# A change to a kernel

A Trainium2 kernel in raw Bass. Each change is traced through the code before it is run; then its result is given, and at the end why.

## The inputs

From the reference program:

~~~python
D_MODEL = 1024
BATCH = 1
SEQ = 256
DEPTH = 2
HEAD_DIM = 64
N_Q_HEADS = 8
N_KV_HEADS = 2
GQA_GROUP = N_Q_HEADS // N_KV_HEADS
ATTN_WIDTH = N_Q_HEADS * HEAD_DIM
KV_WIDTH = N_KV_HEADS * HEAD_DIM
QKV_COLS = ATTN_WIDTH + 2 * KV_WIDTH
CONV_WIDTH = D_MODEL - ATTN_WIDTH
IN_COLS = QKV_COLS + 3 * CONV_WIDTH
D_FF = 2752
BLOCK = 128
WINDOW = 128
N_BUCKETS = 32
MAX_DISTANCE = 128
GRID_W = 64
ROPE_THETA = 10000.0
SHORT_K = 3
HYENA_EMB = 33
HYENA_FILTER_WIDTH = 64
HYENA_MIN_DECAY = math.log(1e-2) / 0.3
HYENA_MAX_DECAY = math.log(1e-2) / 1.5
EPS = 1e-6
NEG_INF = -1e30
N_EVEN = (DEPTH + 1) // 2
N_ODD = DEPTH // 2
N_HEADS = D_MODEL // HEAD_DIM
A_HEADS = N_HEADS // 2
A_BRANCHES = ((128, 1), (512, 4), (2048, 16))
B_HEADS = N_HEADS - A_HEADS
B_Q_RANK = D_MODEL // 4
IDX_HEADS = 8
IDX_DIM = 32
TOPK_MAX = 256
C_HEADS = N_HEADS
C_KV_HEADS = C_HEADS // 8
C_WINDOW = 128
D_FF_2 = 2816
NUM_BUCKETS = 32
MAX_DISTANCE_2 = 2048
N_EVEN_2 = (DEPTH + 1) // 2
def setup_inputs(seed=0):
    out = dict(first_inputs(seed))
    for name, value in second_inputs(seed + 1).items():
        if name != "x":
            out[name + "_2"] = value
    return out
def setup_inputs(seed=0):
    import zlib
    import numpy as np
    out = dict(_drawn_inputs(seed))
    spreads = {}
    factors = {'rel_table': 2.869,
     'a_qk_g': 8.0,
     'a_sink': 8.0,
     'b_conv_b': 5.644,
     'c_qk_g': 8.0,
     'd_conv_b': 3.372,
     'd_f_b1': 3.349,
     'd_f_b2': 3.477,
     'd_f_b3': 3.146,
     'd_f_freq': 4.665,
     'final_g_2': 2.867,
     'hyb_cq_g_2': 4.24,
     'swa_sinks_2': 4.274}
    for name, (base, spread) in spreads.items():
        noise = np.random.default_rng([zlib.crc32(name.encode()), seed]).standard_normal(out[name].shape)
        drawn = base * np.exp(spread * noise) if base else spread * noise
        out[name] = __import__('jax').numpy.asarray(drawn.astype(out[name].dtype))
    for name, factor in factors.items():
        out[name] = (out[name] * factor).astype(out[name].dtype)
    return out
~~~

## The kernel

This version passes the check below. Parts that the changes do not touch are left out, as marked.

~~~python
import math
from contextlib import ExitStack
import numpy as np
import concourse.bass as bass
from concourse import mybir
F32 = mybir.dt.float32
BF16 = mybir.dt.bfloat16
F32R = mybir.dt.float32r
ALU = mybir.AluOpType
ACT = mybir.ActivationFunctionType
AX = mybir.AxisListType
P = 128
D = 1024
KD = D // P
S = 256
TT = S // P
NFF = 22
# ... lines 18 to 25 left out
NPAIR = 3
NDOWN = 3
MODR = 4
AHEAD = 2
# ... lines 30 to 46 stand in the diff
    at, out = 0, {}
    for name, w in widths.items():
# ... lines 49 to 51 left out
PAR_AT, PAR_W = offsets(PAR)
CST_AT, CST_W = offsets(CST)
CST0_AT, CST0_W = offsets(CST0)
STAGES = [("ffn", 66), ("ab", 26), ("ffn", 66), ("ffn", 66), ("cd", 26), ("ffn", 66),
          ("ffn", 66), ("hy", 33), ("ffn", 66), ("ffn", 66), ("sw", 18), ("ffn", 66)]
FIRST = []
# ... lines 58 to 64 left out
def split_groups():
    entry, steps, own, leave = [], {}, {}, {}
    for i, (kind, blocks) in enumerate(STAGES):
        f, after = FIRST[i], FIRST[i] + -(-blocks // 3)
        entry.append([(f, 2)] if kind != "ffn" else [(f + 1, 0), (f + 1, 1)] if i and STAGES[i - 1][0] != "ffn" else [])
# ... lines 70 to 85 stand in the diff
    if _kind == "ffn":
        for _j in range(NFF):
            SPLITS += STEPS[_i, _j]
# ... lines 89 to 94 left out
DOWN_TRIPLES = sorted(DOWN_NO)
def spread(first, last, slots, less=0):
# ... lines 97 to 107 stand in the diff
    pair_end, down_end = {}, {}
    for i, (kind, blocks) in enumerate(STAGES):
        f = FIRST[i]
        for n in range(-(-blocks // 3)):
            pair_end[f + n] = 3 * (f + n) + (2 if kind == "ffn" else 3.2)
# ... lines 113 to 130 left out
PAIRS = {
# ... lines 132 to 150 left out
def build(nc, stream, wmod, par, cst, cst0, xT, crow, out):
    scratch = nc.dram_tensor("bias_rows", (4, 16, 512), F32)
    with ExitStack() as ctx:
        def sb(name, shape, dt=F32):
            return ctx.enter_context(nc.sbuf_tensor(name, shape, dt))
        def sem(name):
            return ctx.enter_context(nc.semaphore(name))
# ... lines 158 to 191 left out
        a_hi = at("a_hi", prob_at, [P, LAG + 1, S], F32R)
        a_lo = at("a_lo", prob_at + 3072, [P, LAG + 1, S], F32R)
        KR = at("KR", KR_at, [P, TT, 512])
        KI = at("KI", KI_at, [P, TT, 512])
        cq_hi = at("cq_hi", KI_at, [P, 2, S], F32R)
        cq_lo = at("cq_lo", KI_at + 2048, [P, 2, S], F32R)
        par_s = at("par_s", par_at, [P, PAR_W])
        cst_s = at("cst_s", cst_at, [P, CST_W])
        condb = at("condb", condb_at, [P, D])
        gu = at("gu", gu_at, [P, 2, 2, S])
        ctx.enter_context(nc.sbuf_tensor("arena", [P, (room[0] - base) // 4], F32))
        macc = sb("macc", [P, 2, KD])
        ones = sb("ones", [P, P])
        modT = sb("modT", [P, NMOD, KD])
        ada = sb("ada", [P, 3, KD])
        sh = sb("sh", [P, 2, KD])
        ng63 = sb("ng63", [P, 48])
        rs = sb("rs", [P, S])
# ... lines 210 to 231 left out
        def mod_slot(g, k):
            if g < 2 and k >= MODR:
                return biasT[:].rearrange("p h c -> p (h c)")[:, 2048 + (k - MODR) * D:2048 + (k - MODR + 1) * D]
            if (6, 4) <= (g, k) < (8, 0):
                return biasT[:].rearrange("p h c -> p (h c)")[:, 4096 + k % 2 * D:4096 + (k % 2 + 1) * D]
            return modw[:, k % MODR, :]
# ... lines 238 to 256 left out
        wide = biasT[:].rearrange("p h c -> p (h c)")
        zc = qb
# ... lines 259 to 266 stand in the diff
        f_sq = f_taps.rearrange("p d t c -> p (d t) c")
        f_sum, f_dif = KI[:], KR[:]
        f_all = qb[:, 2:4, :].rearrange("p k s -> p (k s)")
        sig, act_in = gu[:, :, 0, :], gu[:, :, 1, :]
# ... lines 271 to 280 left out
        acc = ctx.enter_context(nc.psum_tensor("acc", [P, 4 * 512], F32))
        pwv = ctx.enter_context(nc.psum_tensor("pw", [P, (LAG + 1) * 512], F32))
        pw = [pwv[:, i * 512:(i + 1) * 512] for i in range(LAG + 1)]
        pssq = ctx.enter_context(nc.psum_tensor("pssq", [P, 512], F32))
# ... lines 285 to 287 left out
        def pa(name, i=0, w=1, rows=P):
            o, _ = PAR_AT[name]
            return par_s[0:rows, o + i:o + i + w]
# ... lines 291 to 308 left out
        triple_used = sem("triple_used")
        mod_load = [sem(f"mod_load{i}") for i in range(2 * MODR)]
        mod_late = [sem(f"mod_late{i}") for i in range(MODR)]
        mod_used = sem("mod_used")
        cond_in = sem("cond_in")
# ... lines 314 to 317 left out
        mod_done = sem("mod_done")
        par_in, rest_in, cst_in, cst0_in, x_in = sem("par_in"), sem("rest_in"), sem("cst_in"), sem("cst0_in"), sem("x_in")
        ones_set = sem("ones_set")
        tab_step, sums_joined, fg_scaled = sem("tab_step"), sem("sums_joined"), sem("fg_scaled")
        cond_done = sem("cond_done")
# ... lines 323 to 326 left out
        affine_ready, h_hi_ready, h_ready = sem("affine_ready"), sem("h_hi_ready"), sem("h_ready")
        gu_ready, silu_done, gated_ready = sem("gu_ready"), sem("silu_done"), sem("gated_ready")
        a_hi_ready, act_ready = sem("a_hi_ready"), sem("act_ready")
# ... lines 330 to 341 left out
        cq_sq, cq_mm, cq_ready, idx_mm = sem("cq_sq"), sem("cq_mm"), sem("cq_ready"), sem("idx_mm")
        qidx_ready, wqb_mm, relu_done, relu_used, idx_scores = sem("qidx_ready"), sem("wqb_mm"), sem("relu_done"), sem("relu_used"), sem("idx_scores")
# ... lines 344 to 351 stand in the diff
        for i, (kind, _) in enumerate(STAGES):
            if kind == "ffn":
# ... lines 354 to 364 left out
        kinds = [kind for kind, _ in STAGES]
# ... lines 366 to 395 left out
        SW_SPLITS = {p: OWN[STAGE_OF["sw"]][a + 1:b + 1] for p, a, b in ((0, 3, 5), (1, 5, 6), (2, 6, 7), (3, 7, 8), (4, 8, 9),
                                                                         (5, 9, 10), (7, 10, 11), (8, 11, 12))}
# ... lines 398 to 414 stand in the diff
                w = D if half(t) else 2 * D
                sp.dma_start(land_p[:, t % NPAIR].rearrange("p b n -> p (b n)")[:, 0:w], stream[t, :, 0:w]).then_inc(land_load[t % NPAIR], 16)
            def load_down(t):
                n = DOWN_NO[t]
# ... lines 419 to 438 stand in the diff
                        if what == "pair":
                            load_pair(which)
                        else:
                            load_down(which)
                    if i == 0 and n == 10:
                        sp.dma_start(par_s[:, PAR_FIRST:PAR_W], par[:, PAR_FIRST:PAR_W]).then_inc(rest_in, 16)
                        sp.dma_start(oh_s[0:99, :], cst0[0:99, 0:HOT // 2]).then_inc(cst0_in, 16)
                    if i == 0 and n == 15:
                        sp.dma_start(cst_s[:], cst).then_inc(cst_in, 16)
                    if i == 2 and n == 0:
                        sp.wait_ge(ssq_ready, 3)
                        sp.dma_start(late_s, cst0[:, HOT:CST0_W]).then_inc(decay_in, 16)
            for k, n in ((0, 2), (2, 2), (4, 2), (6, 1), (7, 1)):
                sp.wait_ge(affine_ready, KD * 6 + k + n)
                sp.dma_start(out[:, k:k + n, :], h[:, k:k + n, :]).then_inc(out_saved, 16)
            sp.wait_ge(out_saved, 80)
        @block.gpsimd
        def _(pool):
# ... lines 457 to 462 stand in the diff
                pool.wait_ge(tab_step, n)
# ... lines 464 to 471 stand in the diff
            o1, o2 = PAR_AT["ng1"][0], PAR_AT["ng2"][0]
            pool.wait_ge(par_in, 16)
            g.tensor_scalar(par_s[:, o1:o1 + 48], par_s[:, o1:o1 + 48], TWICE, None, ALU.mult).then_inc(gains_set, 1)
            load_mods(2 * KD, 4 * KD)
            pool.wait_ge(rest_in, 16)
            g.tensor_scalar(ng63[:], par_s[:, o2:o2 + 48], ONCE, None, ALU.mult).then_inc(gains_set, 1)
# ... lines 478 to 506 left out
        def _(pe):
            mm = nc.tensor.matmul
            def await_triple(t, blocks=3):
                pe.wait_ge(lo_ready, SPLIT_NO[t, blocks - 1])
            def product(o, lhs, rhs, start, stop):
                mm(o, lhs[0], rhs[0], start=start, stop=False, skip_group_check=True)
                return mm(o, lhs[1], rhs[1], start=False, stop=stop, skip_group_check=True)
            def weights(t, b, i, j, n=P):
                return [r(t, b)[:, i * n + j.start:i * n + j.stop] for r in (hi_block, low_block)]
# ... lines 516 to 557 left out
            def turn_root(n):
                pe.wait_ge(root_ready, ROOT["norm", n])
                for tt in range(TT):
                    m = mm(pssq[:, tt:tt + 1], rs[0:1, tt * P:(tt + 1) * P], ones[0:1, 0:1], start=(tt == 0), stop=True,
                           skip_group_check=True)
# ... lines 563 to 570 left out
            def ffn(i):
                f0, t0 = ffn_no[i] * NFF, FIRST[i]
                def up(j):
                    await_triple(t0 + j, 1)
                    if f0 + j > LAG:
                        pe.wait_ge(act_ready, f0 + j - LAG)
                    if i in RAW and j in (LAG + 1, LAG + 2):
                        pe.wait_ge(raw_scaled, 2 * RAW.index(i) + 2)
                        pe.wait_ge(bias_out, 2 * RAW.index(i) + 2)
                    for b in range(1 if half(t0 + j) else 2):
                        if b:
                            if j == 1 and deferred(i):
# ... lines 583 to 590 stand in the diff
                def up_first(j=0):
                    for k in range(KD):
                        pe.wait_ge(h_ready, KD * i + k + 1)
                        for b in range(2):
                            if k == 0:
                                await_triple(t0 + j, b + 1)
# ... lines 597 to 599 left out
                def up_raw(j):
                    pe.wait_ge(shift_ready, RAW.index(i) + 1)
                    for k in range(KD):
                        pe.wait_ge(raw_ready, KD * RAW.index(i) + k + 1)
                        if (j, k) == (1, 1):
                            sumsq_of_sum(i)
                        for b in range(2):
                            if k == 0:
                                await_triple(t0 + j, b + 1)
# ... lines 609 to 638 stand in the diff
                        m = product(accv[:, k, :], weights(t0 + j, 2, k, slice(0, P)), [a_hi[:, j % (LAG + 1), :], a_lo[:, j % (LAG + 1), :]],
                                    start=(j == 0 and k % 2 == 0), stop=(j == NFF - 1))
                    if k == KD - 1:
                        m.then_inc(triple_used, 1)
                    return m
                for j in range(NFF):
                    if i == 2 and j in LAYER_AT:
# ... lines 646 to 662 stand in the diff
                    else:
                        up(j)
                    for k in range(KD if j >= LAG else 0):
                        down(j - LAG, k)
# ... lines 667 to 716 left out
            def pair_scores(i, kind, p):
                qc, kc, vc, bias, _, oc = PAIRS[kind][p]
# ... lines 719 to 1029 left out
            def mixer_hy(i):
# ... lines 1031 to 1045 left out
                for p in range(11):
# ... lines 1047 to 1062 left out
                    if p == 7:
                        await_evac(23)
# ... lines 1065 to 1072 stand in the diff
                if kind == "ffn":
                    ffn(i)
# ... lines 1075 to 1089 left out
        @block.scalar
        def _(act):
# ... lines 1092 to 1099 stand in the diff
                    act.wait_ge(filt_mm, which + 1)
                    fn(f_rows[0:n, which, :], acc[0:n, which * 512:(which + 1) * 512], ACT.Copy, scale=8.0).then_inc(rows_ready, 1)
            def filter_layer(l):
                act.wait_ge(filt_dve, l + 1)
                fn(fh(l), ft(0), ACT.Sin).then_inc(filt_act, 1)
# ... lines 1105 to 1111 left out
            def root_of(n):
                act.wait_ge(ssq_ready, n + 1)
                inverse_root(("norm", n), rs[:], pssq[:, 0:S], 1.0 / D)
            def root_table():
                nc.scalar.preload_act_table_set("natural_log_exp_and_others")
            def warm(func):
                fn(warmed[:], ones[0:1, 0:1], func)
# ... lines 1119 to 1121 left out
            def squares(n):
                for k in range(KD):
                    square(n, k)
# ... lines 1125 to 1145 left out
            def norm_raw(n):
                root_table()
                for k in range(KD):
                    act.wait_ge(x_updated, KD * (n - 1) + k + 1)
                    fn(raw_hi[:, k, :], x[:, k, :], ACT.Copy, scale=ada[:, 1, k:k + 1]).then_inc(raw_hi_ready, 1)
                    if k % 2:
                        for q in (k - 1, k):
                            fn(sq[:, q, :], x[:, q, :], ACT.Square).then_inc(sq_ready, 1)
                    if k == KD - 3:
                        split_high(LEAVE.get(n - 1, []))
                split_high(ENTRY[n] + STEPS[n, 0][0:2])
                root_of(n)
                warm(ACT.Silu)
                for k in range(KD):
# ... lines 1160 to 1175 stand in the diff
                    return
                if n in RAW:
# ... lines 1178 to 1184 stand in the diff
                    for k in range(KD):
                        square(n, k)
                        if k >= 3 and k % 2:
                            for q in (k - 3, k - 2):
                                fn(h[:, q, :], x[:, q, :], ACT.Copy, scale=pa("fg", q)).then_inc(fg_scaled, 1)
# ... lines 1190 to 1200 left out
            def split_high(group):
                for t, b in group:
                    if t >= NT:
                        continue
                    assert SPLITS[high[0]] == (t, b), (SPLITS[high[0]], t, b)
                    high[0] += 1
                    if b < 2:
                        act.wait_ge(land_load[t % NPAIR], 16 * (t // NPAIR + 1))
                    else:
                        act.wait_ge(down_load[DOWN_NO[t] % NDOWN], 16 * (DOWN_NO[t] // NDOWN + 1))
                    fn(hi_block(t, b), land_block(t, b), ACT.Copy, scale=1.0 / TWICE).then_inc(hi_ready, 1)
            def own_high(i, t, blocks=range(3)):
# ... lines 1213 to 1223 stand in the diff
                elif deferred(i):
                    act.wait_ge(scaled, (f - 4) * NFF + j + 1)
                    fn(sig[:, j % 2, :], sig[:, j % 2, :], ACT.Silu).then_inc(silu_done, 1)
                else:
                    act.wait_ge(gu_ready, f * NFF + j + 1)
                    fn(sig[0:r, j % 2, :], pw[j % (LAG + 1)][0:r, 0:S], ACT.Silu).then_inc(silu_done, 1)
                between = STEPS[i, j][0:1] if smooth(i, j) else []
# ... lines 1231 to 1244 stand in the diff
                if kind == "cd":
                    act.wait_ge(pair_t, g - 1)
                    for a in range(2):
                        for tt in range(TT):
                            q = 2 * a + tt
                            ins = fn(pb_cd[g % 2][:, a, tt, :], (pw[2], pssq)[a][:, tt * S:(tt + 1) * S], ACT.Exp, scale=SCALE,
                                     bias=nb[:, g % 2, q:q + 1], accum_out=dn[:, g % 2, q:q + 1])
# ... lines 1252 to 1460 left out
        def _(dve):
            v = nc.vector
            steps = [0]
            def done(ins):
                steps[0] += 1
                ins.then_inc(dve_step, 1)
                dve.wait_ge(dve_step, steps[0])
# ... lines 1468 to 1486 left out
            def filter_squares():
                dve.wait_ge(filt_act, 4)
                done(v.tensor_tensor(f_sq[:, 0:2, :], f_sq[:, 0:2, :], f_sq[:, 2:4, :], ALU.add))
                v.tensor_tensor(f_all, f_sq[:, 0, :], f_sq[:, 1, :], ALU.add).then_inc(sums_set, 1)
            def filter_spectrum():
                dve.wait_ge(root_ready, ROOT["filter"])
                dve.wait_ge(filt_mm, 13)
                for jt in range(TT):
                    v.tensor_tensor(KR[:, jt, :], acc[:, jt * 512:(jt + 1) * 512], norm_c, ALU.mult)
# ... lines 1496 to 1512 stand in the diff
                for g, k in MOD_AT[i][n] if i in MOD_AT else []:
                    mod_block(g, k)
            def mods_ab(back, b=2):
                for g, k in MOD_AB[back, b]:
                    mod_block(g, k)
            def low_half(n, k):
                dve.wait_ge(h_hi_ready, KD * n + k + 1)
                v.scalar_tensor_tensor(h_lo[:, k, :], x[:, k, :], pa("ng2", (n - 6) * KD + k), h_hi[:, k, :],
                                       ALU.mult, ALU.subtract).then_inc(h_ready, 1)
# ... lines 1522 to 1552 left out
            def scale_shift(n):
                dve.wait_ge(mod_done, 3 * n + 2)
                done(v.scalar_tensor_tensor(ada[:, 0, :], modT[:, 3 * n + 1, :], 1.0, pa("ng1", n * KD, KD), ALU.add, ALU.mult))
                shifts(3 * n)
                twice = modT[:, 3 * n, :].unsqueeze(2).to_broadcast([P, KD, 2])
                v.tensor_scalar(ada[:, 1, :], ada[:, 0, :], ONCE / TWICE, None, ALU.mult)
                done(v.tensor_scalar(raw_shift[:, 0], twice, ONCE, None, ALU.mult))
                v.scalar_tensor_tensor(raw_shift[:, 1], twice, TWICE, raw_shift[:, 0], ALU.mult, ALU.subtract).then_inc(shift_ready, 1)
# ... lines 1561 to 1593 stand in the diff
                    return
                if n in RAW:
# ... lines 1596 to 1602 stand in the diff
                    done(v.scalar_tensor_tensor(ada[:, 0, :], modT[:, 3 * n + 1, :], 1.0, pa("ng1", n * KD, KD), ALU.add, ALU.mult))
                    shifts(3 * n)
                if n == 4:
                    done(join(n, slice(0, 4, 2), slice(4, 6)))
                    done(join(n, slice(0, 4, 2), slice(6, 8)))
                    v.tensor_tensor(sq[:, 0, :], sq[:, 0, :], sq[:, 2, :], ALU.add).then_inc(sum_ready, 1)
# ... lines 1609 to 1620 left out
                    v.scalar_tensor_tensor(h[:, k, :], x[:, k, :], pa("fg", k), rs[:], ALU.mult, ALU.mult).then_inc(affine_ready, 1)
# ... lines 1622 to 1631 left out
            def split_low(group):
                for t, b in group:
                    if t >= NT:
                        continue
                    assert SPLITS[low[0]] == (t, b), (SPLITS[low[0]], t, b)
                    low[0] += 1
                    dve.wait_ge(hi_ready, SPLIT_NO[t, b])
                    hi, fine, rows = hi_block(t, b), low_block(t, b), slice(0, P)
                    if b == 2 and half(t):
                        fine, rows = hi, slice(P // 2, P)
                    v.scalar_tensor_tensor(fine[rows], hi[rows], -ONCE, land_block(t, b)[rows], ALU.mult, ALU.add).then_inc(lo_ready, 1)
# ... lines 1643 to 1703 left out
            def ffn(i):
                f0, t0 = ffn_no[i] * NFF, FIRST[i]
                def gated_raw(j):
                    dve.wait_ge(bias_out, 2 * RAW.index(i) + j + 1)
                    dve.wait_ge(silu_done, f0 + j + 1)
                    dve.wait_ge(triple_used, t0 + j - LAG)
                    v.scalar_tensor_tensor(act_in[:, j, :], act_in[:, j, :], bsb[:, 2 * j + 1:2 * j + 2], sig[:, j, :],
                                           ALU.add, ALU.mult).then_inc(gated_ready, 1)
                    dve.wait_ge(a_hi_ready, f0 + j + 1)
                    v.scalar_tensor_tensor(a_lo[:, j, :], act_in[:, j, :], TWICE, a_hi[:, j, :], ALU.mult, ALU.subtract).then_inc(act_ready, 1)
                    if j == 0:
# ... lines 1715 to 1743 stand in the diff
                    if i == 2 and j in TAP_AT:
                        filter_tap(TAP_AT.index(j))
                    if deferred(i):
                        dve.wait_ge(gu_ready, f0 + j + 1)
                        v.tensor_tensor(gu[:, j % 2], pw[j % (LAG + 1)][:].rearrange("p (b s) -> p b s", b=2),
                                        rs[:].unsqueeze(1).to_broadcast([P, 2, S]), ALU.mult).then_inc(scaled, 1)
# ... lines 1750 to 1788 left out
                    v.scalar_tensor_tensor(backwards(18 + c), proj[:, c, :].rearrange("p (t s) -> p t s", t=TT), pa("aqg", 0),
                                           r[:, c, :].rearrange("p (t s) -> p t s", t=TT), ALU.mult, ALU.mult)
                return v.scalar_tensor_tensor(proj[:, 4, :], proj[:, 4, :], pa("aqg", 1), r[:, 4, :], ALU.mult, ALU.mult)
            def pair_bias(i, kind, p):
                bias, sinks, g = PAIRS[kind][p][3], PAIRS[kind][p][4], pair_no[i] + p
# ... lines 1794 to 1878 left out
                    done(v.scalar_tensor_tensor(ucv[:, c, 1:S], pw[n % 2][:, 0:S - 1], pa("dcw", c), ucv[:, c, 1:S], ALU.mult, ALU.add))
                    v.scalar_tensor_tensor(ucv[:, c, 0:S - 1], pw[n % 2][:, 1:S], pa("dcw", 24 + c), ucv[:, c, 0:S - 1],
                                           ALU.mult, ALU.add).then_inc(conv_evac, 1)
# ... lines 1882 to 1898 left out
                    done(v.scalar_tensor_tensor(u, zc[:, c, :], pa("skip", c), inv_bank[c], ALU.mult, ALU.add))
# ... lines 1900 to 1909 left out
                v.scalar_tensor_tensor(rope_c[:, 0:4, :], proj[:, 0:4, :], pa("cqg", 0),
                                       cs("cos").unsqueeze(1).to_broadcast([P, 4, S]), ALU.mult, ALU.mult)
                v.scalar_tensor_tensor(rope_c[:, 4, :], proj[:, 4, :], pa("cqg", 1), cs("cos"), ALU.mult, ALU.mult)
# ... lines 1913 to 2077 left out
                done(v.tensor_scalar(u, z, pa("bcw", 4 + c), pa("bcb", c), ALU.mult, ALU.add))
                done(v.scalar_tensor_tensor(u[:, 1:S], z[:, 0:S - 1], pa("bcw", c), u[:, 1:S], ALU.mult, ALU.add))
                done(v.scalar_tensor_tensor(u[:, 0:S - 1], z[:, 1:S], pa("bcw", 8 + c), u[:, 0:S - 1], ALU.mult, ALU.add))
# ... lines 2081 to 2083 left out
            def mixer_ab(i):
# ... lines 2085 to 2110 left out
                pair_out(i, "ab", 2)
                own_low(i, t + 6)
# ... lines 2113 to 2125 stand in the diff
                    sinks()
                if kind == "ffn":
                    ffn(i)
                elif kind == "sw":
# ... lines 2130 to 2138 left out
def _constants():
# ... lines 2140 to 2142 left out
    def put(dst, at, name, value):
        o, w = at[name]
        dst[:value.shape[0], o:o + value.shape[1]] = value
# ... lines 2146 to 2177 left out
    both = np.where(rel > 0, 16, 0) + bucket(np.abs(rel), 8, 16, 128 / 8)
# ... lines 2179 to 2198 left out
def _params(a):
    f = np.float32
    par = np.zeros((P, PAR_W), f)
    def put(name, value):
        o, w = PAR_AT[name]
        value = np.asarray(value, f)
        assert value.shape[1] == w, (name, value.shape)
        par[:value.shape[0], o:o + w] = value
    def cols(m):
# ... lines 2208 to 2213 stand in the diff
    put("fg", cols(a["final_g_2"][None]))
    for name, src in (("aqg", "a_qk_g"), ("cqg", "c_qk_g")):
        put(name, np.concatenate([a[src][0].T, a[src][0].T], axis=0))
    put("bcw", cols(a["b_conv_w"][0]))
# ... lines 2218 to 2231 left out
        put(name, np.concatenate([table, table, table, np.ones((3, table.shape[1]), f)], axis=0))
    return par
def _stream(a):
# ... lines 2235 to 2240 left out
    def ffn(t, w1, w3, w2):
# ... lines 2242 to 2258 left out
        return np.take(w.reshape(shape), halves(n), axis=axis).reshape(w.shape)
    order = iter(((0, 0), (0, 1), (1, 0), (1, 1)))
    order2 = iter(((0, 0), (0, 1), (1, 0), (1, 1)))
    for i, (kind, _) in enumerate(STAGES):
# ... lines 2263 to 2268 left out
        if kind in ("ab", "cd"):
            l = 0 if kind == "ab" else 1
            w, wo = a["w_in"][l], a["w_out"][l]
            cols = tiles(np.concatenate([heads(w[:, :512], 1, 8), w[:, 512:]], axis=1))
            parts = [cols[CHUNKS[kind]] if kind in CHUNKS else cols,
                     tiles(np.concatenate([heads(wo[:512], 0, 8), wo[512:]], axis=0))]
        elif kind == "hy":
# ... lines 2276 to 2279 left out
            cols = np.concatenate([tiles(np.concatenate([w[:, :2816]] + [w[:, 2816:2848]] * 4, axis=1)),
# ... lines 2281 to 2291 left out
    return np.ascontiguousarray(blocks.transpose(0, 2, 1, 3)).reshape(NT, P, 3 * D)
def kernel(**inputs):
    import concourse.bacc as bacc
    from concourse.bass_utils import run_bass_kernel_spmd
# ... lines 2296 to 2301 stand in the diff
        crow=np.ascontiguousarray(a["c"].reshape(1, D)),
    )
# ... lines 2304 to 2310 left out
~~~

## The check

Each version is built for the chip and then run in the instruction-level simulator with its race detector on. The run must end, and the outputs must be finite and agree with the reference within bounds. A version can fail by a data race, a semaphore race, a deadlock, NaN or inf, wrong values, a read of memory that it has not written, or a refusal by the build. The simulator fills memory that was never written with NaN and refuses most reads of bytes that still belong to an earlier tile. The race detector takes semaphore waits and drains, with what follows from them, as order. Queue order serves between TensorE's matmuls and transposes, except in the row-tile case below; on another engine it does not order a compute instruction's write after an earlier compute instruction's read, whatever the distance. It also counts as data races, when nothing orders them, two engines on one PSUM bank and 32-partition quadrant, reads included; two matmuls from different row tiles of one tiling mode into one bank and quadrant; and two Pool instructions in which different Q7 cores both read or both write the same 16 partitions, the cores being counted from each operand's start partition. A wait on an engine's compute instruction covers its earlier compute instructions. Most reads of SBUF or PSUM bytes last written under another tensor's name are refused, padding included.

## Change 1, to the kernel above

~~~diff
--- before.py
+++ after.py
@@ -30,17 +30,17 @@
 LAG = 2
 NMOD = 18
 MOD0 = 1
-UNSHIFTED = 3
+FIRST_MODS = 2
 AB_MODS = ((2, 2, 4), (3, 2, 4), (8, 1, 4))
 ONCE, TWICE = 63.0, 64.0
 MAGIC = 1.5 * 2.0 ** 23
 TWO_PI_HI = 6.28125
 TWO_PI_LO = 2 * math.pi - 6.28125
-PAR = dict(bmod=144, ng1=48, ng2=48, fg=8, aqg=2, cqg=2, bcw=12, bcb=4, dcw=36, dcb=12, skip=4,
+PAR = dict(bmod=144, ng1=48, cond=8, ng2=48, fg=8, aqg=2, cqg=2, bcw=12, bcb=4, dcw=36, dcb=12, skip=4,
            hcq=2, sinkA=8, sinkC=16, fw1=64, fw2=64, fw3=64, fw4=1024, fb=3, ff=1, tab1=8, tab2=16)
 CST = dict(ident=128, anti=128, blk=128, rot=128, cos=256, sin=256, C=512, S=512, Ci=512,
            Si=512, causal=512)
-PAR_FIRST = 192
+PAR_FIRST = 200
 CST0 = dict(oh=2048, zT=256, decay=1024)
 HOT = 2048
 def offsets(widths):
@@ -70,16 +70,14 @@
         if kind == "ffn":
             for j in range(NFF):
                 steps[i, j] = [(f + j + 2, b) for b in range(1 if half(f + j + 2) else 2)] + [(f + j, 2)]
-            if i == 0:
-                steps[0, 0] = []
         else:
             own[i] = [(f + 1, 2)] + [(t, b) for t in range(f + 2, after) for b in range(3) if 3 * (t - f) + b < blocks]
             leave[i] = [(after, 0), (after, 1)]
     return entry, steps, own, leave
 ENTRY, STEPS, OWN, LEAVE = split_groups()
 def smooth(i, j):
-    return j >= (UNSHIFTED if i == 0 else 2 if i in RAW else 1 if i >= 6 else 0)
-BEGIN = [(0, 0), (0, 1), (1, 0), (1, 1), (2, 0), (2, 1), (0, 2)]
+    return j >= (2 if i in RAW else 1 if i >= 6 else 0)
+BEGIN = [(0, 0), (0, 1), (1, 0), (1, 1)]
 SPLITS = list(BEGIN)
 for _i, (_kind, _blocks) in enumerate(STAGES):
     SPLITS += ENTRY[_i]
@@ -97,11 +95,10 @@
     blocks = [(g, k) for g in range(first, last) for k in range(KD)][:(last - first) * KD - less]
     cut = [len(blocks) * s // slots for s in range(slots + 1)]
     return [blocks[cut[s]:cut[s + 1]] for s in range(slots)]
-MOD_AT = {0: [[]] * 3 + spread(2, 7, 18, 4) + [[]], 2: [[]] * 3 + spread(8, 12, 17) + [[]] * 2,
+MOD_AT = {0: [[]] + spread(2, 7, 20, 4) + [[]], 2: [[]] * 3 + spread(8, 12, 17) + [[]] * 2,
           3: [[]] * 3 + spread(12, 17, 17) + [[]] * 2, 5: [[]] * 3 + spread(17, 18, 18) + [[]]}
 RAW = (2, 3, 5)
 MOD_FIRST = {min(some[0] for some in MOD_AT[i] if some): i for i in (2, 5)}
-SHIFT0 = {1: [(1, k) for k in range(4)], 2: [(1, k) for k in range(4, KD)]}
 _ab = iter([(6, k) for k in range(4, KD)] + [(7, k) for k in range(KD)])
 MOD_AB = {(back, b): [next(_ab) for _ in range(count)] for back, b, count in AB_MODS}
 def load_groups():
@@ -259,8 +256,8 @@
         neg_sink = sb("neg_sink", [P, 24])
         raw_hi, raw_lo, raw_shift = raw_both[:, 0, :, 0:S], raw_both[:, 1, :, 0:S], raw_both[:, :, :, S:S + 2]
         bsb = sb("bsb", [P, 4])
-        shift0 = sb("shift0", [P, 2, KD, 2], F32R)
-        bias0 = sb("bias0", [P, 2 * UNSHIFTED])
+        condz = sb("condz", [P, KD, 32])
+        mod_rows = (KR, KI)
         spare = proj[:].rearrange("p c s -> p (c s)")
         f_rows = wide[0:16, HOT:2 * HOT].rearrange("h (s j) -> h s j", s=4)
         f_taps = spare[:, 2816:4864].rearrange("p (d t c) -> p d t c", d=2, t=TT)
@@ -344,8 +341,9 @@
         root_ready, ln_done = sem("root_ready"), sem("ln_done")
         raw_hi_ready, raw_ready, shift_ready = sem("raw_hi_ready"), sem("raw_ready"), sem("shift_ready")
         bias_out, raw_scaled = sem("bias_out"), sem("raw_scaled")
-        plain_hi_ready, plain_ready, shift0_ready = sem("plain_hi_ready"), sem("plain_ready"), sem("shift0_ready")
-        bias0_mm, bias0_out = sem("bias0_mm"), sem("bias0_out")
+        shift_set = sem("shift_set")
+        condz_set, condz_ready = sem("condz_set"), sem("condz_ready")
+        mod_taken, mod_copied, mod_turned = sem("mod_taken"), sem("mod_copied"), sem("mod_turned")
         out_saved = sem("out_saved")
         ffn_no, proj_no = {}, {}
         nf = np_ = 0
@@ -398,17 +396,14 @@
         block = ctx.enter_context(nc.Block())
         @block.sync
         def _(sp):
-            sp.dma_start(condb[:], bass.AP(crow.tensor, 0, [[0, P], [1, D]])).then_inc(cond_in, 16)
             def load_mod(g, k):
                 if g:
-                    sp.wait_ge(mod_used, k + 1)
+                    sp.wait_ge(mod_taken, k + 1)
                 sp.dma_start(mod_slot(g, k), wmod[g, k]).then_inc(mod_load[k], 16)
             def load_pair(t):
                 if t >= NPAIR:
                     old = max(i for i in range(NSTAGE) if FIRST[i] <= t - NPAIR)
-                    if t - NPAIR < UNSHIFTED:
-                        sp.wait_ge(bias0_mm, 1 if t == NPAIR else 2)
-                    elif kinds[old] == "ffn":
+                    if kinds[old] == "ffn":
                         sp.wait_ge(gu_ready, ffn_no[old] * NFF + t - NPAIR - FIRST[old] + 1)
                     else:
                         sp.wait_ge(triple_used, t - NPAIR + 1)
@@ -419,20 +414,17 @@
                 if n >= NDOWN:
                     sp.wait_ge(triple_used, DOWN_TRIPLES[n - NDOWN] + 1)
                 sp.dma_start(land_d[:, n % NDOWN], stream[t, :, 2 * D:3 * D]).then_inc(down_load[n % NDOWN], 16)
+            sp.dma_start(par_s[:, 0:PAR_FIRST], par[:, 0:PAR_FIRST]).then_inc(par_in, 16)
+            sp.dma_start(x[:], xT).then_inc(x_in, 16)
+            for k in range(KD):
+                load_mod(0, k)
             load_pair(0)
-            for k in range(2):
-                load_mod(0, k)
-            sp.dma_start(x[:], xT).then_inc(x_in, 16)
-            sp.dma_start(par_s[:, 0:PAR_FIRST], par[:, 0:PAR_FIRST]).then_inc(par_in, 16)
-            for k in range(2, KD):
-                load_mod(0, k)
+            for k in range(KD):
+                load_mod(1, k)
             load_pair(1)
-            for k in range(4):
-                load_mod(1, k)
             load_pair(2)
             load_down(0)
-            for k in range(4, KD):
-                load_mod(1, k)
+            sp.dma_start(condb[:], bass.AP(crow.tensor, 0, [[0, P], [1, D]])).then_inc(cond_in, 16)
             for i, (kind, blocks) in enumerate(STAGES):
                 for n, t in enumerate(range(FIRST[i], AFTER[i])):
                     for what, which in LOADS[i, n]:
@@ -457,6 +449,7 @@
             g = nc.gpsimd
             g.memset(eps_col[:], EPS)
             g.memset(no_sink[:], 3e38).then_inc(no_sink_set, 1)
+            g.memset(condz[:], 0.0).then_inc(condz_set, 1)
             g.memset(ones[:], 1.0).then_inc(ones_set, 1)
             def table_step(n, ins):
                 ins.then_inc(tab_step, 1)
@@ -464,8 +457,11 @@
             def load_mods(first, last):
                 for n in range(first, last):
                     g, k = n // KD, n % KD
-                    held = 2 * MODR if n < 2 * KD + MODR else 2 if 6 * KD + 4 <= n < 8 * KD else MODR
-                    pool.wait_ge(mod_used, n - held + 1)
+                    if n < 2 * KD + MODR:
+                        pool.wait_ge(mod_taken, n - KD + 1)
+                    else:
+                        held = 2 if 6 * KD + 4 <= n < 8 * KD else MODR
+                        pool.wait_ge(mod_used, n - 2 * KD - held + 1)
                     if (g, k) in MOD_FIRST:
                         pool.wait_ge(triple_used, FIRST[MOD_FIRST[g, k]])
                     pool.dma_start(mod_slot(g, k), wmod[g, k]).then_inc(mod_late[k % MODR], 16)
@@ -583,8 +579,6 @@
                                 sumsq_of_sum(i)
                             await_triple(t0 + j, 2)
                         for k in range(KD):
-                            if i == 0 and j == UNSHIFTED and b == 0:
-                                pe.wait_ge(h_ready, k + 1)
                             m = product(pw[j % (LAG + 1)][:, b * S:(b + 1) * S], weights(t0 + j, b, k, slice(0, P)), hidden(k),
                                         start=(b == 0 and k == 0), stop=(k == KD - 1))
                     m.then_inc(gu_ready, 1)
@@ -609,30 +603,10 @@
                             m = product(raw_bank(i, j)[:, b, 0:S + 2], weights(t0 + j, b, k, slice(0, P)), [raw_both[:, h, k, :] for h in range(2)],
                                         start=(k == 0), stop=(k == KD - 1))
                     m.then_inc(gu_ready, 1)
-                def up_plain(j):
-                    for b in range(2):
-                        await_triple(t0 + j, b + 1)
-                        for k in range(KD):
-                            if j == b == 0:
-                                pe.wait_ge(plain_ready, k + 1)
-                            m = product(pw[j][:, b * S:(b + 1) * S], weights(t0 + j, b, k, slice(0, P)), [raw_hi[:, k, :], raw_lo[:, k, :]],
-                                        start=(b == 0 and k == 0), stop=(k == KD - 1))
-                    m.then_inc(gu_ready, 1)
-                def shift0_products(j):
-                    pe.wait_ge(shift0_ready, 1)
-                    for b in range(2):
-                        await_triple(t0 + j, b + 1)
-                        for k in range(KD):
-                            o = 2 * j + b
-                            m = product(pssq[:, S + 2 * o:S + 2 * o + 2] if j == 0 else acc[:, 1536 + 2 * o:1538 + 2 * o], weights(t0 + j, b, k, slice(0, P)), [shift0[:, 0, k, :], shift0[:, 1, k, :]],
-                                        start=(j < 2 and b == 0 and k == 0), stop=(k == KD - 1))
-                    return m
                 def down(j, k):
                     if k == 0:
                         pe.wait_ge(act_ready, f0 + j + 1)
                         await_triple(t0 + j, 3)
-                    if i == j == 0 and k == KD - 2:
-                        pe.wait_ge(bias0_out, 2)
                     if half(t0 + j):
                         m = mm(accv[:, k, :], weights(t0 + j, 2, k, slice(0, P))[0], a_hi[:, j % (LAG + 1), :], start=False, stop=False, skip_group_check=True)
                     else:
@@ -646,17 +620,10 @@
                         filter_layer(LAYER_AT.index(j))
                     if i == 2 and j in TAP_AT:
                         filter_tap(TAP_AT.index(j))
-                    if i == 0 and j < UNSHIFTED:
-                        up_plain(j)
-                        if j == UNSHIFTED - 1:
-                            shift0_products(0).then_inc(bias0_mm, 1)
-                            for later in range(1, UNSHIFTED):
-                                m = shift0_products(later)
-                            m.then_inc(bias0_mm, 1)
-                    elif j < 2 and i in RAW:
+                    if j < 2 and i in RAW:
                         pe.wait_ge(act_ready, f0)
                         up_raw(j)
-                    elif i and j == (2 if i in RAW else 0):
+                    elif j == (2 if i in RAW else 0):
                         if f0:
                             pe.wait_ge(act_ready, f0)
                         up_first(j)
@@ -1065,8 +1032,31 @@
                         await_evac(24)
                     out_part(i, "hy", p)
                 merge_rest(i, "hy")
+            def mod_first(g):
+                for n in range(KD):
+                    pe.wait_ge(mod_load[n], 16 * (g + 1))
+                    h = n // 4
+                    for u in range(2):
+                        kc = n % 4 * 2 + u
+                        q = kc % 4 * 32
+                        m = mm(acc[q:q + 32, (2 * g + h) * 512:(2 * g + h + 1) * 512], condz[:, kc, :],
+                               mod_slot(g, n)[:, u * 512:(u + 1) * 512], start=(kc < 4), stop=(kc >= 4), skip_group_check=True)
+                    m.then_inc(mod_taken, 1)
+            def mod_turn(g):
+                for h in range(2):
+                    pe.wait_ge(mod_copied, 2 * g + h + 1)
+                    for c in range(4):
+                        o = g * KD + 4 * h + c
+                        m = mm(pw[2][:, o:o + 1], mod_rows[g][:, h, c * P:(c + 1) * P], ones[:, 0:1], start=(o == 0), stop=True,
+                               skip_group_check=True)
+                m.then_inc(mod_turned, 1)
             pe.wait_ge(ones_set, 1)
             sumsq(0)
+            pe.wait_ge(condz_ready, 1)
+            mod_first(0)
+            mod_turn(0)
+            mod_first(1)
+            mod_turn(1)
             for i, (kind, blocks) in enumerate(STAGES):
                 if i == 1:
                     sumsq(i)
@@ -1092,8 +1082,9 @@
             fn = nc.scalar.activation
             act.wait_ge(ones_set, 1)
             fn(warmed[:], ones[0:1, 0:1], ACT.Silu)
-            act.wait_ge(cond_in, 16)
-            fn(condb[:], condb[:], ACT.Silu).then_inc(cond_done, 1)
+            act.wait_ge(par_in, 16)
+            act.wait_ge(condz_set, 1)
+            fn(condz[:, :, 0], pa("cond", 0, KD), ACT.Silu).then_inc(condz_ready, 1)
             def bias_rows():
                 act.wait_ge(rest_in, 16)
                 for which, n in enumerate((8, 8, 8, 16)):
@@ -1160,16 +1151,24 @@
                     act.wait_ge(affine_ready, KD * n + k + 1)
                     fn(h_hi[:, k, :], h[:, k, :], ACT.Identity, scale=ONCE / TWICE, bias=sh[:, 0, k:k + 1]).then_inc(h_hi_ready, 1)
                 split_high(STEPS[n, 0][2:])
-            def norm_plain():
+            def mod_rows_out(g):
+                for h in range(2):
+                    act.wait_ge(mod_taken, g * KD + 4 * h + 4)
+                    fn(mod_rows[g][:, h, :], acc[:, (2 * g + h) * 512:(2 * g + h + 1) * 512], ACT.Copy).then_inc(mod_copied, 1)
+            def norm_first():
+                squares(0)
+                root_table()
+                root_of(0)
+                mod_rows_out(0)
+                split_high(BEGIN[0:2])
+                mod_rows_out(1)
+                warm(ACT.Silu)
+                act.wait_ge(shift_set, 2)
                 for k in range(KD):
-                    act.wait_ge(affine_ready, k + 1)
-                    fn(raw_hi[:, k, :], h[:, k, :], ACT.Copy, scale=ONCE / TWICE).then_inc(plain_hi_ready, 1)
-                split_high(BEGIN[2:])
-                warm(ACT.Silu)
-                act.wait_ge(shift0_ready, 1)
-            def hidden_plain(ks):
-                for k in ks:
                     fn(h_hi[:, k, :], h[:, k, :], ACT.Identity, scale=ONCE / TWICE, bias=sh[:, 0, k:k + 1]).then_inc(h_hi_ready, 1)
+                split_high(BEGIN[2:4])
+                act.wait_ge(cond_in, 16)
+                fn(condb[:], condb[:], ACT.Silu).then_inc(cond_done, 1)
             def norm(n):
                 if deferred(n):
                     norm_deferred(n)
@@ -1178,7 +1177,7 @@
                     norm_raw(n)
                     return
                 if n == 0:
-                    norm_plain()
+                    norm_first()
                     return
                 root_table()
                 if n == NSTAGE:
@@ -1213,11 +1212,7 @@
                 split_high([(t, b) for b in blocks if (t, b) in OWN[i]])
             def silu(f, j):
                 r = unit_rows(FIRST[i] + j)
-                if i == 0 and j < UNSHIFTED:
-                    act.wait_ge(gu_ready, j + 1)
-                    act.wait_ge(bias0_out, min(j, 1) + 1)
-                    fn(sig[:, j % 2, :], pw[j][:, 0:S], ACT.Silu, bias=bias0[:, 2 * j:2 * j + 1]).then_inc(silu_done, 1)
-                elif i in RAW and j < 2:
+                if i in RAW and j < 2:
                     act.wait_ge(raw_scaled, 2 * RAW.index(i) + j + 1)
                     act.wait_ge(bias_out, 2 * RAW.index(i) + j + 1)
                     fn(sig[:, j % 2, :], sig[:, j % 2, :], ACT.Silu, bias=bsb[:, 2 * j:2 * j + 1]).then_inc(silu_done, 1)
@@ -1231,14 +1226,8 @@
                 split_high(between)
                 act.wait_ge(gated_ready, f * NFF + j + 1)
                 fn(a_hi[0:r, j % (LAG + 1), :], act_in[0:r, j % 2, :], ACT.Copy, scale=ONCE).then_inc(a_hi_ready, 1)
-                if i == j == 0:
-                    hidden_plain(range(KD))
                 if j or not (deferred(i) or i in RAW):
                     split_high(STEPS[i, j][len(between):])
-            split_high(BEGIN[0:2])
-            squares(0)
-            root_table()
-            root_of(0)
             def pair_exp(i, kind, p):
                 sinks, g = PAIRS[kind][p][4], pair_no[i] + p
                 act.wait_ge(pair_b, g + 1)
@@ -1496,17 +1485,14 @@
                     ins = v.tensor_tensor(KI[:, jt, :], acc[:, (2 + jt) * 512:(3 + jt) * 512], norm_c, ALU.mult)
                 ins.then_inc(spectrum_ready, 1)
             def mod_block(g, k):
-                if g < 2:
-                    dve.wait_ge(mod_load[k], 16 * (g + 1))
-                else:
-                    dve.wait_ge(mod_late[k % MODR], (g - 2) * (16 * KD // MODR) + 16 * (k // MODR + 1))
-                if k == 0 and g >= 2:
+                dve.wait_ge(mod_late[k % MODR], (g - 2) * (16 * KD // MODR) + 16 * (k // MODR + 1))
+                if k == 0:
                     dve.wait_ge(mod_done, g - 1)
                 v.scalar_tensor_tensor(mod_slot(g, k), mod_slot(g, k), 1.0, condb[:], ALU.mult, ALU.mult,
                                        accum_out=macc[:, g % 2, k:k + 1]).then_inc(mod_used, 1)
                 if k == KD - 1:
                     o = PAR_AT["bmod"][0]
-                    dve.wait_ge(mod_used, g * KD + KD)
+                    dve.wait_ge(mod_used, (g - 1) * KD)
                     v.tensor_tensor(modT[:, g, :], macc[:, g % 2, :], par_s[:, o + g * KD:o + (g + 1) * KD],
                                     ALU.add).then_inc(mod_done, 1)
             def mods(i, n):
@@ -1561,33 +1547,31 @@
             def shifts(g):
                 v.tensor_scalar(sh[:, 0, :], modT[:, g, :], ONCE, None, ALU.mult)
                 done(v.tensor_scalar(sh[:, 1, :], modT[:, g, :], TWICE, None, ALU.mult))
-            def norm_plain():
-                dve.wait_ge(mod_done, 1)
+            def mod_total(g):
+                o = PAR_AT["bmod"][0]
+                dve.wait_ge(mod_turned, g + 1)
+                v.tensor_tensor(modT[:, g, :], pw[2][:, g * KD:(g + 1) * KD], par_s[:, o + g * KD:o + (g + 1) * KD],
+                                ALU.add).then_inc(mod_done, 1)
+                dve.wait_ge(mod_done, g + 1)
+            def norm_first():
+                dve.wait_ge(par_in, 16)
+                mod_total(0)
                 dve.wait_ge(gains_set, 1)
                 done(v.scalar_tensor_tensor(ada[:, 0, :], modT[:, 0, :], 1.0, pa("ng1", 0, KD), ALU.add, ALU.mult))
                 dve.wait_ge(root_ready, ROOT["norm", 0])
-                for k in range(KD + 2):
-                    if k < KD:
-                        v.scalar_tensor_tensor(h[:, k, :], x[:, k, :], ada[:, 0, k:k + 1], rs[:], ALU.mult, ALU.mult).then_inc(affine_ready, 1)
-                    if k >= 2:
-                        dve.wait_ge(plain_hi_ready, k - 1)
-                        v.tensor_tensor(raw_lo[:, k - 2, :], h[:, k - 2, :], raw_hi[:, k - 2, :], ALU.subtract).then_inc(plain_ready, 1)
-                split_low(BEGIN[2:4])
-                for g, k in SHIFT0[1]:
-                    mod_block(g, k)
-                split_low(BEGIN[4:6])
-                for g, k in SHIFT0[2]:
-                    mod_block(g, k)
-                dve.wait_ge(mod_done, 2)
-                shifts(1)
-                twice = modT[:, 1, :].unsqueeze(2).to_broadcast([P, KD, 2])
-                done(v.tensor_scalar(shift0[:, 0], twice, ONCE, None, ALU.mult))
-                v.scalar_tensor_tensor(shift0[:, 1], twice, TWICE, shift0[:, 0], ALU.mult, ALU.subtract).then_inc(shift0_ready, 1)
-            def hidden_plain(ks):
-                for k in ks:
+                for k in range(KD):
+                    v.scalar_tensor_tensor(h[:, k, :], x[:, k, :], ada[:, 0, k:k + 1], rs[:], ALU.mult, ALU.mult).then_inc(affine_ready, 1)
+                split_low(BEGIN[0:2])
+                mod_total(1)
+                v.tensor_scalar(sh[:, 1, :], modT[:, 1, :], TWICE, None, ALU.mult).then_inc(shift_set, 1)
+                dve.wait_ge(affine_ready, KD)
+                v.tensor_scalar(sh[:, 0, :], modT[:, 1, :], ONCE, None, ALU.mult).then_inc(shift_set, 1)
+                for k in range(KD):
                     dve.wait_ge(h_hi_ready, k + 1)
                     v.scalar_tensor_tensor(h_lo[:, k, :], h[:, k, :], sh[:, 1, k:k + 1], h_hi[:, k, :],
                                            ALU.add, ALU.subtract).then_inc(h_ready, 1)
+                split_low(BEGIN[2:4])
+                dve.wait_ge(cond_done, 1)
             def norm(n):
                 if deferred(n):
                     norm_deferred(n)
@@ -1596,7 +1580,7 @@
                     norm_raw(n)
                     return
                 if n == 0:
-                    norm_plain()
+                    norm_first()
                     return
                 if n < 6:
                     dve.wait_ge(mod_done, 3 * n + 2)
@@ -1715,29 +1699,7 @@
                         raw_out(i, 1)
                     else:
                         split_low(STEPS[i, j])
-                def gated_plain(j):
-                    if j == 0:
-                        split_low(BEGIN[6:])
-                    if j == 0:
-                        dve.wait_ge(bias0_mm, 1)
-                        v.tensor_copy(bias0[:, 0:2], pssq[:, S:S + 4].rearrange("p (o t) -> p o t", t=2)[:, :, 0]).then_inc(bias0_out, 1)
-                    dve.wait_ge(bias0_out, min(j, 1) + 1)
-                    dve.wait_ge(silu_done, j + 1)
-                    if j > LAG:
-                        dve.wait_ge(triple_used, j - LAG)
-                    v.scalar_tensor_tensor(act_in[:, j % 2, :], pw[j][:, S:2 * S], bias0[:, 2 * j + 1:2 * j + 2], sig[:, j % 2, :],
-                                           ALU.add, ALU.mult).then_inc(gated_ready, 1)
-                    dve.wait_ge(a_hi_ready, j + 1)
-                    v.scalar_tensor_tensor(a_lo[:, j, :], act_in[:, j % 2, :], TWICE, a_hi[:, j, :], ALU.mult, ALU.subtract).then_inc(act_ready, 1)
-                    if j == 0:
-                        dve.wait_ge(bias0_mm, 2)
-                        v.tensor_copy(bias0[:, 2:2 * UNSHIFTED], acc[:, 1540:1536 + 4 * UNSHIFTED].rearrange("p (o t) -> p o t", t=2)[:, :, 0]).then_inc(bias0_out, 1)
-                        hidden_plain(range(KD))
-                    split_low(STEPS[i, j])
                 def gated(j):
-                    if i == 0 and j < UNSHIFTED:
-                        gated_plain(j)
-                        return
                     if i in RAW and j < 2:
                         gated_raw(j)
                         return
@@ -2113,13 +2075,6 @@
                 pair_out(i, "ab", 3)
                 mods_ab(8, 1)
                 residual_gate(i)
-            dve.wait_ge(cond_done, 1)
-            split_low(BEGIN[0:2])
-            for k in range(KD):
-                if k == KD - 1:
-                    dve.wait_ge(par_in, 16)
-                    dve.wait_ge(x_in, 16)
-                mod_block(0, k)
             for i, (kind, blocks) in enumerate(STAGES):
                 norm(i)
                 if kind == "ab":
@@ -2208,6 +2163,7 @@
         m = np.asarray(m, f)
         m = m.reshape(-1, m.shape[-1] // P, P)
         return m.transpose(2, 0, 1).reshape(P, -1)
+    put("cond", cols(a["c"].reshape(1, D)))
     put("bmod", cols(a["b_mod"].reshape(18, D)[FIRST_SCALE]))
     put("ng1", cols(a["norm_g"].reshape(6, D)))
     put("ng2", cols(a["norm_g_2"].reshape(6, D)))
@@ -2296,6 +2252,9 @@
     a = {name: np.asarray(value) for name, value in inputs.items()}
     cst, cst0 = _constants()
     wmod = np.ascontiguousarray(a["w_mod"].reshape(2, D, 9, KD, P).transpose(0, 2, 3, 4, 1).reshape(NMOD, KD, P, D)[FIRST_SCALE])
+    for g in range(FIRST_MODS):
+        rows = wmod[g].reshape(D, D).T.reshape(4, 2, P, 2, 512)
+        wmod[g] = rows.transpose(3, 0, 2, 1, 4).reshape(KD, P, D)
     arrays = dict(
         stream=_stream(a), wmod=wmod, par=_params(a), cst=cst, cst0=cst0,
         xT=np.ascontiguousarray(a["x"][0].T.reshape(KD, P, S).transpose(1, 0, 2)),
~~~

### Trace

1. The hunks, in order.
- Constants: `FIRST_MODS = 2`; `cond=8` enters `PAR` after `ng1`; `PAR_FIRST` becomes 200.
- Splits: `steps[0, 0]` is kept, `BEGIN` has four entries, `MOD_AT[0]` starts at slot 1.
- Buffers: `condz` [128, 8, 32], `mod_rows = (KR, KI)`; `shift0`, `bias0` go.
- Semaphores: `shift_set`, `condz_set`, `condz_ready`, `mod_taken`, `mod_copied`, `mod_turned` are new.
- SP: loads reordered; `load_mod` waits on `mod_taken`; `condb` loads last; `load_pair` loses `bias0_mm`.
- Pool: memset of `condz`; new waits in `load_mods`.
- PE: `up_plain`, `shift0_products` go; stage 0 uses `up_first`; `mod_first` writes `acc` banks 0 to 3; `mod_turn` writes `pw[2]`.
- ACT: Silu into `condz`; `mod_rows_out`, `norm_first`.
- DVE: `mod_block` for g ≥ 2 only; `mod_total`, `norm_first`; the prologue goes.
- Host: `put("cond")`, new layout of `wmod[0:2]`.

2. Parameters: 144 + 48 + 8 = 200, so the first DMA carries `cond`. `cols` of a (1, 1024) row gives [p, k] = c[k·128 + p], width 8. `condz[:, :, 0]` is written after `par_in` 16 and `condz_set` 1; PE waits `condz_ready`, which follows the memset of the other 31 columns.

3. Layout. Old `wmod[g]` is [k, p, d] = W[d, k·128 + p]. `reshape(D, D).T` is [d, o]; the reshape gives [a, u, p, h, j] with d = (2a + u)·128 + p, o = 512h + j. After the transpose, slot n = 4h + a holds [p, u·512 + j]. The kernel uses `h = n // 4`, `kc = n % 4 * 2 + u`, which matches. The final reshape of a transposed view copies, so the assignment does not alias.

4. Accumulation in `mod_first`. For n = 0: kc 0, 1, partitions 0 and 32, start. For n = 1: kc 2, 3, partitions 64 and 96, start. For n = 2, 3: kc 4 to 7 add onto the same quadrants. Does one start clear another group's bits? The Trainium skill, "PSUM — Partial Sum Buffer", states that a first matmul clears only the bank in the quadrants it writes and that groups in different quadrants are independent. All four use 128 rows, one row tile. Output at partition 96: "TensorE: Matmul & The Clock Gate" lists 0/32/64/96 as tile positions, with N = 512 one bank; the same page notes a quadrant 3 bug in the XBUS table, so a small refusal risk stays. All 128 partitions are written, non-leading rows with zeros.

5. `mod_turn`: lhsT `mod_rows[g][:, h, c*P:(c+1)*P]` times `ones[:, 0:1]` sums over partitions into column o = 8g + 4h + c, the layout `modT[p, k]`. Only o = 0 starts; columns 1 to 15 find cleared bits and overwrite. Values are right.

6. `acc` banks. ACT copies bank 2g + h after `mod_taken` ≥ 8g + 4h + 4: 4, 8, 12, 16. While ACT reads bank 0, PE writes bank 1; likewise banks 2 and 3. Later `down` writes follow `mod_copied` 4, awaited in `mod_turn(1)`.

7. Bank of `pw[2]`. DVE `mod_total(0)` reads `pw[2][:, 0:8]` after `mod_turned` 1. PE `mod_turn(1)` writes columns 8 to 15 of the same bank, all quadrants. Is the read ordered before that write? `mod_turn(1)` waits `mod_copied` 3, given by ACT `mod_rows_out(1)`. Before that ACT runs `split_high(BEGIN[0:2])`, waiting on `land_load`, `mod_rows_out(0)`, `root_of(0)` and `mod_taken` 12. `mod_taken` 9 to 16 depend on `mod_load`, whose SP waits are `mod_taken` from PE. None of these passes through DVE. `sumsq(0)` and `root_of(0)` precede `mod_total(0)`, which is now DVE's first instruction. `mod_done` 1 is awaited by DVE alone in the printed lines. So PE never learns that the read has finished before it writes the bank. The same PSUM page states that disjoint columns of one bank and quadrant still collide. The check counts this pair as a data race.

8. Could a hidden wait close step 7? `inverse_root`, `square` and `sumsq` are left out; they run before `mod_turned` 1 can be raised (`sumsq(0)` precedes `mod_first(0)` on PE, `root_of(0)` precedes `mod_copied` 1 on ACT), so they cannot wait on `mod_total(0)` without a cycle. `mod_first`, `mod_turn`, `mod_rows_out` and `split_high` are printed whole. The gap stands on printed lines.

9. Later use of `pw[2]`: `up(2)` follows `h_ready`, which DVE raises after `mod_total(1)` and its `mod_done` wait. Ordered.

10. Slot reuse. `load_mod(1, k)` waits `mod_taken` k + 1, raised on the last matmul of slot k; matmuls complete in order. Pool n = 16: `mod_taken` 9, the read of slot (1, 0), `modw[0]`. n = 20: `mod_used` 20 − 16 − 4 + 1 = 1, block (2, 0). n = 52: held 2 gives 35; old value 51 less 16 removed increments. `mod_block` last block, g = 2: `mod_used` 8, correct. `mod_load[k]` second DMA is issued after the wait for 16 was consumed, so no ambiguous count.

11. First norm. ACT waits `shift_set` 2; DVE waits `affine_ready` 8 before the second increment, so all `h` and both `sh` rows are covered, including DVE's own read of `sh[:, 1]` through `h_hi_ready`. DVE reads `x` after `root_ready`, which follows the squares; the `x_in` wait in `square` is left out.

12. Split order: `BEGIN`, then `STEPS[0, 0]` = (2,0), (2,1), (0,2), the same total order, so `SPLIT_NO` holds. `smooth(0, 0)` is true, so (2,0) is split before the `gated_ready` wait; it needs pair 2, loaded without a wait on compute. `load_pair(3)` waits `gu_ready` 1.

13. Deadlock? DVE: `mod_total(0)`, root, `split_low` on `hi_ready` 1, 2 (ACT before `mod_rows_out(1)`), `mod_total(1)`, `h_hi_ready`, `cond_done`. ACT raises each without waiting on a later DVE step. SP reaches `condb` after `mod_taken` 8. `mod_block(2, 0)` now runs at j = 1; Pool needs only `mod_taken` and `mod_used`. No cycle.

14. Space: `condz` adds 1024 bytes per partition, `cond` 32; 152 go. The total cannot be formed. `KR`, `KI` are written under their own names before `mod_turn` reads them; their next writers come stages later.

15. Weighing. Layout, flags and counts agree. The one fault is step 7: DVE's read of bank `pw[2]` and PE's writes in `mod_turn(1)` have no wait between them. In time, `mod_turn(1)` comes well after the read, since eight slot loads lie between, so the report depends on the detector judging by semaphore order, which the check states it does. A refusal over partition 96 or space would come first but has weaker support. The forecast is a data race on that bank.

Verdict before the run: it fails with a data race (chance of passing: 22 in 100).

### Result

The version failed with a data race.

~~~text
PsumBankConflict: PSUM bank conflict (core 0): PE WRITE(pw) and the earlier DVE READ(pw) both use PSUM bank 6, partitions 0-31, and nothing orders them: the earlier instruction is DVE instruction #1 and engine PE is only synchronized with DVE instructions through #0.
Prior Instruction I-16426 : DVE TensorTensor wait:S[mod_turned]>=1 out=[dt.float32@modT_set:[[144, 128], [1, 8]]] in=[dt.float32@pw_set+1024:[[1536, 128], [1, 8]], dt.float32@par_s_74_set:[[1598, 128], [1, 8]]] op=AluOpType.add  update:S[mod_done]++1
Current Instruction I-1332 :  PE Matmult wait:S[mod_copied]>=3 out=[dt.float32@pw_set+1032:[[1536, 128], [1, 1]]] in=[dt.float32@ones_set:[[128, 128], [1, 1]], dt.float32@KI_71_set:[[1024, 128], [1, 128]]] start_tensor_calc=False stop_tensor_calc=True tile_size=(128, 128) tile_position=(0, 0) 
~~~

## Trying a fix

Step 7 found this fault. DVE instruction #1 is the `TensorTensor` of `mod_total(0)`, and the `Matmult` that waits for `mod_copied` 3 opens `mod_turn(1)`, both on bank 6 of `pw`. The repair makes PE wait for `mod_done` 1 there.

~~~diff
--- before.py
+++ after.py
@@ -1044,4 +1044,6 @@
                     m.then_inc(mod_taken, 1)
             def mod_turn(g):
+                if g:
+                    pe.wait_ge(mod_done, g)
                 for h in range(2):
                     pe.wait_ge(mod_copied, 2 * g + h + 1)
~~~

`mod_done` 1 is raised by the reading instruction itself, so every write of `mod_turn(1)` follows the read. `mod_total(0)` needs only `par_in` and `mod_turned` 1, so no cycle arises. The second increment of `mod_done` needs `mod_turned` 2, which follows the new wait, so its count is safe. No space is added. The remaining risk is a second fault behind this one, such as an overlap of `KR` or `KI` in left-out lines or a value error. Chance of passing: 77 in 100.

The patched version passed the check.

The run confirms that the `mod_done` wait orders the read before `mod_turn(1)`, with no cycle, value error or overlap reported; the patched version was not run on a chip. The patch cures the fault. It gives up any overlap of the add in `mod_total(0)` with `mod_turn(1)`, while `mod_first(1)` may still run beside it. The same wait before `mod_first(1)` would serve too, with more order than needed.

## Why change 1 failed

The deciding rule is the check's: two engines on one PSUM bank and quadrant need a wait between them, reads included. The Trainium skill, "PSUM — Partial Sum Buffer", states it too, for disjoint columns as well. Before the change, DVE's `mod_block` summed these groups from SBUF, so no matmul took part. A chip is exposed if the read is delayed into `mod_turn(1)`: that page gives a collision error and wrong reads.

The trace in hindsight. The forecast was right, and step 7 decided it; step 8 excluded left-out waits by a cycle argument. One clause of step 12 is false: pair 2 is not loaded without a wait on compute, since `load_pair(2)` stands on SP behind the `mod_taken` 1 to 8 waits of `load_mod(1, k)`. PE raises these in `mod_first(0)`, so no deadlock follows. In step 13, "ACT raises each" is too broad: `mod_turned` comes from PE and `gains_set` from Pool. "Pool needs only `mod_taken` and `mod_used`" is too narrow: in the printed lines Pool also waits for `par_in` before these loads, which SP's first DMA raises, so no cycle follows. Step 15 is too firm in saying that eight slot loads lie between the read and `mod_turn(1)`: each `load_mod(1, k)` waits only for `mod_taken` k + 1, which PE raises before `mod_turned` 1, so no printed wait puts a load after the read. Step 11 rested on the left-out `x_in` wait, step 14 on a space total that could not be formed. The build accepted both versions, which settles the refusal doubts of steps 4 and 14. The patched version keeps the layout, flags, columns and counts of steps 2 to 6 and 10 to 13, so its pass bears them out in the simulator, apart from those clauses.

To carry over. When new matmul groups are packed into different columns of one PSUM bank, follow the waits of each later group's first matmul back to every earlier VectorE or ScalarE access to that bank and quadrant; disjoint columns give no protection, a wait, a separate bank or a separate quadrant does.
